# A change to a kernel

A Trainium2 kernel in raw Bass for eight cores. Each change is traced through the code before it is run; then its result is given, and at the end why.

## The inputs

From the reference program:

~~~python
D_MODEL = 1024
BATCH = 16
SEQ = 256
DEPTH = 4
DEC_BATCH = 8
DEC_SEQ = 1024
PAST_LEN = 256
GRID_W = 64
N_HEADS = 8
N_KV_HEADS = 2
HEAD_DIM = 64
GQA_GROUP = N_HEADS // N_KV_HEADS
ATTN_W = N_HEADS * HEAD_DIM
KV_W = N_KV_HEADS * HEAD_DIM
POOL_WINDOWS = (2, 4, 8, 16)
N_POOL_GROUPS = 4
POOL_W = D_MODEL // 2
POOL_GROUP_W = POOL_W // N_POOL_GROUPS
MIX_W = ATTN_W + POOL_W
IN_W = ATTN_W + 2 * KV_W + POOL_W
D_FF = 2816
CONV_W = 3
WINDOW = 128
BLOCK = 128
ROPE_BASE = 10000.0
LN_EPS = 1e-5
DEEPNORM_ALPHA = (2 * DEPTH) ** 0.25
DEEPNORM_BETA = (8 * DEPTH) ** -0.25
ATTN_SCALE = HEAD_DIM ** -0.5
NEG_INF = -1e30
def setup_inputs(seed: int = 0) -> dict:
    key = jax.random.key(seed)
    ks = jax.random.split(key, 24)
    f32 = jnp.float32
    def nrm(k, shape, scale):
        return jax.random.normal(k, shape, f32) * scale
    x_prompt = nrm(ks[0], (BATCH, SEQ, D_MODEL), 1.0)
    x_sample = nrm(ks[1], (DEC_BATCH, DEC_SEQ, D_MODEL), 1.0)
    cache_k = nrm(ks[2], (DEC_BATCH, DEPTH, PAST_LEN, N_KV_HEADS, HEAD_DIM), 1.0)
    cache_v = nrm(ks[3], (DEC_BATCH, DEPTH, PAST_LEN, N_KV_HEADS, HEAD_DIM), DEEPNORM_BETA)
    c = nrm(ks[4], (DEC_BATCH, D_MODEL), 1.0)
    c_ctx = nrm(ks[5], (D_MODEL,), 1.0)
    w_mod = nrm(ks[6], (DEPTH, D_MODEL, 6 * D_MODEL), 0.5 * D_MODEL ** -0.5)
    b_mod = nrm(ks[7], (DEPTH, 6 * D_MODEL), 0.01)
    cols = jnp.arange(IN_W)
    v_cols = (cols >= ATTN_W + KV_W) & (cols < ATTN_W + 2 * KV_W)
    w_in = nrm(ks[8], (DEPTH, D_MODEL, IN_W), D_MODEL ** -0.5) * jnp.where(v_cols, DEEPNORM_BETA, 1.0)
    attn_sink = nrm(ks[9], (DEPTH, N_HEADS), 0.5)
    w_pool = nrm(ks[10], (DEPTH, N_POOL_GROUPS, POOL_GROUP_W, POOL_GROUP_W), POOL_GROUP_W ** -0.5)
    pool_scale = 1.0 + nrm(ks[11], (DEPTH, POOL_W), 0.1)
    w_out = nrm(ks[12], (DEPTH, MIX_W, D_MODEL), DEEPNORM_BETA * MIX_W ** -0.5)
    ln1_g = 1.0 + nrm(ks[13], (DEPTH, D_MODEL), 0.05)
    ln1_b = nrm(ks[14], (DEPTH, D_MODEL), 0.02)
    w_up = nrm(ks[15], (DEPTH, D_MODEL, 2 * D_FF), D_MODEL ** -0.5)
    conv_w = jnp.array([0.0, 1.0, 0.0], f32)[None, :, None] + nrm(ks[16], (DEPTH, CONV_W, 2 * D_FF), 0.3)
    conv_b = nrm(ks[17], (DEPTH, 2 * D_FF), 0.02)
    w_down = nrm(ks[18], (DEPTH, D_FF, D_MODEL), DEEPNORM_BETA * D_FF ** -0.5)
    ln2_g = 1.0 + nrm(ks[19], (DEPTH, D_MODEL), 0.05)
    ln2_b = nrm(ks[20], (DEPTH, D_MODEL), 0.02)
    return {'x_prompt': x_prompt, 'x_sample': x_sample, 'cache_k': cache_k, 'cache_v': cache_v,
            'c': c, 'c_ctx': c_ctx, 'w_mod': w_mod, 'b_mod': b_mod, 'w_in': w_in,
            'attn_sink': attn_sink, 'w_pool': w_pool, 'pool_scale': pool_scale, 'w_out': w_out,
            'ln1_g': ln1_g, 'ln1_b': ln1_b, 'w_up': w_up, 'conv_w': conv_w, 'conv_b': conv_b,
            'w_down': w_down, 'ln2_g': ln2_g, 'ln2_b': ln2_b}
~~~

## The kernel

This version passes the check below. Parts that the changes do not touch are left out, as marked.

~~~python
from contextlib import ExitStack
import numpy as np
import concourse.bass as bass
import concourse.mybir as mybir
from concourse.bass_utils import run_bass_kernel_spmd
F32 = mybir.dt.float32
BF16 = mybir.dt.bfloat16
AF = mybir.ActivationFunctionType
ALU = mybir.AluOpType
DEPTH = 4
D = 1024
NTOK = 1536
# ... lines 13 to 17 left out
HALF_PAIRS = (14, 8)
# ... lines 19 to 35 left out
    def up(self, key, by=1):
        self.n += by
        self.at[key] = self.n
        return self.h, by
class Dry:
    def then_inc(self, h, by):
        return self
    def matmul(self, *a, **k):
        return self
# ... lines 45 to 51 left out
    def wait_ge(self, sem, key):
        if not self.real:
            return
        v = sem.at[key]
        if v > self.met.get(sem.name, 0):
            self.met[sem.name] = v
            self.op.wait_ge(sem.h, v)
def seg(name):
    return (0, 512, 2, 256, 0) if name == 'P' else (512, 1024, 1, 1024, 1)
def skewed(units, nst, reverse=True):
    out = []
    for step in range(len(units) + nst - 1):
        for k in (range(nst - 1, -1, -1) if reverse else range(nst)):
            n = step - k
            if 0 <= n < len(units):
                out.append((k, n, units[n]))
    return out
class Plan:
# ... lines 70 to 85 left out
        self.A, self.B, self.U = [], [], []
# ... lines 87 to 112 left out
    def layer(self, l, pinned):
# ... lines 114 to 116 left out
        units = [('q', 0, 'P'), ('q', 1, 'P'), ('k', 0, 'P'), ('kvp', 0, 'P'), ('k', 0, 'S'),
# ... lines 118 to 123 left out
        for k, n, (kind, c, sg) in skewed(units, 4):
# ... lines 125 to 129 left out
            elif k == 0 or (k == 3 and (kind == 'p' or (kind in 'qk' and sg == 'S'))):
                seq.append((kind, c, sg, k, self.slot()))
                self.used(*((n, l) for n, u in (('wq', ('q', 3, 'S')), ('wpp', ('p', 3, 'P')), ('wkv', ('vs', 0, 'S'))) if k == 0 and u == (kind, c, sg)))
            elif k == 1 and kind not in ('mod', 'kc'):
# ... lines 134 to 140 stand in the diff
            for j in (i - 1, i, i + 1):
# ... lines 142 to 154 stand in the diff
        up, npc, j0 = [], 0, 0
        for hf in range(2):
            first = 2 if hf == 0 else 1
            groups = [list(range(first))] + [[jp] for jp in range(first, HALF_PAIRS[hf] // 2)]
# ... lines 159 to 201 left out
    def layer_norm(self, l, which, keys):
        self.pos += 2
        for tb in range(3):
# ... lines 205 to 207 left out
            for c in range(8):
                if tb < 2:
                    self.used()
                self.affines.append((self.pos + (0.1 if tb < 2 else 0.7), (l, which, tb, c)))
def build_program():
# ... lines 213 to 222 stand in the diff
    ident_d = dt("ident", [128, 128], F32, kind="ExternalInput").ap()
    masks_d = dt("masks", [128, 1024], F32, kind="ExternalInput").ap()
    ecf_d = dt("ecf", [128, 256], F32, kind="ExternalInput").ap()
    w_mod = dt("w_mod", [DEPTH, 12, 128, 4096], F32, kind="ExternalInput").ap()
# ... lines 227 to 237 left out
    plan = Plan()
    st = ExitStack()
    with st:
        def sb(n, s, d):
            return st.enter_context(nc.sbuf_tensor(n, s, d))
        xT = sb("xT", [128, 8, NTOK], F32)
        hT = sb("hT", [128, 8, NTOK], BF16)
        vecs = sb("vecs", [128, V_ROWS], F32)
        ropeC = sb("ropeCs", [128, 1024], F32)
        ropeS = sb("ropeSs", [128, 1024], F32)
        rperm = sb("rperms", [128, 128], F32)
        identb = sb("identb", [128, 128], BF16)
# ... lines 250 to 261 stand in the diff
        ring = [sb("ring%d" % i, [128, 4096], BF16) for i in range(NS)]
        wpool = [sb("wpool%d" % i, [128, 4, 128], BF16) for i in range(2)]
        lnm = sb("lnm", [128, 512], F32)
        lnq = sb("lnq", [128, 512], F32)
# ... lines 266 to 272 stand in the diff
        def carve(nwords, dtype, shape=()):
            a = cur[0]
            cur[0] += nwords
            assert cur[0] <= UW, cur[0]
            v = U[:, a:a + nwords]
            if dtype == BF16:
                v = v.bitcast(BF16)
            if len(shape) == 2:
# ... lines 281 to 291 stand in the diff
        dTt = [carve(512, BF16) for _ in range(2)]
# ... lines 293 to 300 stand in the diff
        tgS = [carve(1024, F32) for _ in range(2)]
        taP, tgP = carve(512, F32), carve(512, F32)
# ... lines 303 to 306 left out
        def gated_before(j, sg):
            if sg == 'P':
                return (None if j < 2 else j - 2 if j < 5 else j - 1), 'P'
# ... lines 310 to 317 stand in the diff
        for n in names:
            sems[n] = Sem(n)
            sems[n].h = st.enter_context(nc.semaphore("s_" + n))
        class S:
# ... lines 322 to 329 stand in the diff
        xinsem = [S.xin0, S.xin1, S.xin2]
        wpsem = [S.wpool0, S.wpool1]
# ... lines 332 to 347 left out
        def ring_free(key):
# ... lines 349 to 361 left out
            if kind == 'dn1':
                return S.downmm, (l, 2 * key[2] + 1, 'S')
# ... lines 364 to 369 stand in the diff
                    e.wait_ge(ringsem[plan.at['mod', 0, 1]], ('mod', 0, 1))
                for c in (0, 4):
                    e.op.dma_start(xT[:, c:c + 4, tb * 512:(tb + 1) * 512], xv[:, c:c + 4, tb * 512:(tb + 1) * 512]).then_inc(*xinsem[tb].up(c, 16))
            e.op.dma_start(rperm[:], rperm_d).then_inc(*S.const.up(0, 16))
            e.op.dma_start(ecf[:], ecf_d).then_inc(*S.const.up(1, 16))
# ... lines 375 to 383 stand in the diff
                    e.op.dma_start(nv_out[b, l].rearrange("(k p) d -> p k d", p=128), kvst[:, 2 * b:2 * b + 2, 128:256]).then_inc(*S.kvo.up((l, b), 16))
            for tb in range(3):
# ... lines 386 to 390 left out
        def gpsimd_program(e):
            def const():
                e.op.dma_start(identb[:], ident_d).then_inc(*S.constb.up(0, 16))
                e.op.dma_start(maskb[:].rearrange("p a b -> p (a b)"), masks_d).then_inc(*S.constb.up('all', 16))
# ... lines 395 to 403 stand in the diff
                    if l >= 2:
                        e.wait_ge(S.poolmm, (l - 2, 3, 'P'))
# ... lines 406 to 425 left out
            def gate(l, j, sg):
                c0, n, _, _, _ = seg(sg)
# ... lines 428 to 452 left out
        def tensor_program(e):
            held = {b: () for b in range(8)}
            def claim(banks, *freed):
                for b in banks:
                    for sem, key in held[b]:
                        e.wait_ge(sem, key)
                    held[b] = freed
# ... lines 460 to 473 left out
            def feat(s, sg, lhs, rhs):
                c0, n, _, _, _ = seg(sg)
# ... lines 476 to 487 left out
            def stage_a(l):
                wq, wkv, wpp = rw(('wq', l)), wkv_of(l), rw(('wpp', l))
                for kind, c, sg, k, s in plan.A[l]:
                    if kind == 'mod':
                        mods(0, c)
                    elif k == 0:
# ... lines 494 to 513 left out
                        elif kind == 'vs':
                            claim(two(s), (S.evict, (l, 'vs', 0, 'S')))
                            ringed(('wkv', l))
                            pv8 = flat(s).rearrange("p (a b) -> p a b", a=8)
# ... lines 518 to 521 left out
                        else:
                            claim(two(s), (S.evict, (l, 'kvp', 0, 'P')))
                            ringed(('wkv', l))
                            pv4 = flat(s).rearrange("p (a b) -> p a b", a=4)
# ... lines 526 to 529 left out
                    elif k == 3 and kind == 'p':
# ... lines 531 to 533 left out
                        e.wait_ge(S.win, (l, c, sg, 'd'))
                        for h in range(n // 512):
                            m = e.op.matmul(ps[:, 2 * s + h, :], wpool[l % 2][:, c, :], dTt[0 if sg == 'P' else 1][:, h * 512:(h + 1) * 512], True, True)
                        m.then_inc(*S.poolmm.up((l, c, sg)))
                    elif k == 3:
                        claim(two(s), (S.rope, (l, kind, c, 1, 1)))
                        e.wait_ge(S.const, 'all')
                        e.wait_ge(S.evict, (l, kind, c, 'S'))
                        for h in range(2):
                            m = e.op.matmul(ps[:, 2 * s + h, :], rperm[:], q32[h], True, True)
# ... lines 544 to 554 stand in the diff
                            e.wait_ge(S.evict, (l, 'k', 0, 'P'))
                        else:
                            for c in range(4):
# ... lines 558 to 583 stand in the diff
                    c0 = tb * 512
                    sb0 = 0 if tb % 2 == 0 else 2
                    for step in range(10):
                        if step >= 2:
# ... lines 588 to 590 left out
                            e.wait_ge(S.ysq, (l, which, tb, dc))
                            e.op.matmul(ps[:, sb0, :], ones[:], ybf[dc % 2][:], dc == 0, dc == 7)
                            e.op.matmul(ps[:, sb0 + 1, :], ones[:], ysq[dc % 2][:], dc == 0, dc == 7).then_inc(*S.stat.up((l, which, tb, dc)))
# ... lines 594 to 603 left out
            def stage_c(l):
                def ready(tb, dc):
# ... lines 606 to 609 left out
                    last = 384 if tb == 0 else (512 + 384 if tb == 1 else 1408)
# ... lines 611 to 614 left out
            def stage_u(l):
                for item in plan.U[l]:
# ... lines 617 to 641 left out
                    else:
                        _, _, dc, dcp, sg, s = item
# ... lines 644 to 649 left out
            def stage_d(l):
                def ready(tb, dc):
                    ringed(('dn2', l, dc // 4))
                    e.wait_ge(S.gated, (l, 21, 'P' if tb == 0 else 'S'))
# ... lines 654 to 660 stand in the diff
                stage_a(l)
                stage_b(l)
                stage_c(l)
                stage_u(l)
# ... lines 665 to 674 stand in the diff
                        continue
                    if k == 0:
                        slot[kind, c, sg] = s
                    elif k == 1 and kind != 'mod':
                        s = slot[kind, c, sg]
                        e.wait_ge(S.proj, (l, kind, c, sg))
                        if kind in 'qk' and sg == 'S':
                            if (l, kind, c) != (l, 'k', 0):
                                e.wait_ge(S.rope, (l, 'k', 0, 1, 2) if c == 0 else (l, 'q', c - 1, 1, 2))
                            e.op.copy(q32[0], ps[:, 2 * s, :])
                            e.op.copy(q32[1], ps[:, 2 * s + 1, :]).then_inc(*S.evict.up((l, kind, c, sg)))
# ... lines 686 to 692 stand in the diff
                            LP = L + 16
                            e.op.copy(p32[:, 0:nseq * LP].rearrange("p (a b) -> p a b", a=nseq)[:, :, 8:8 + L],
                                   flat(s)[:, 0:n].rearrange("p (a b) -> p a b", a=nseq)).then_inc(*S.evict.up((l, kind, c, sg)))
                        elif kind == 'vs':
# ... lines 697 to 736 stand in the diff
                e.wait_ge(S.var, (l, which, tb))
                e.op.activation(lnq[:], lnq[:], AF.Ln, bias=epst[:]).then_inc(*S.rstd.up((l, which, tb, 'ln')))
                e.wait_ge(S.rstd, (l, which, tb, 'ln'))
                e.op.activation(lnq[:], lnq[:], AF.Exp, scale=-0.5).then_inc(*S.rstd.up((l, which, tb)))
# ... lines 741 to 749 left out
            def proj_ln(l, which):
                last = which == 2 and l == DEPTH - 1
# ... lines 752 to 768 left out
            def stage_u(l):
# ... lines 770 to 775 left out
                for item in plan.U[l]:
# ... lines 777 to 788 left out
                    e.op.activation(ta[:, 0:n], ps[:, 2 * s, :] if sg == 'P' else flat(s), AF.Identity,
                                    bias=vcol(V_CB + l * 44 + j), scale=vcol(V_CW + (l * 3 + 1) * 44 + j)).then_inc(*S.tap1.up((l, j, sg, 'a')))
# ... lines 791 to 793 left out
                    e.op.activation(tg[:, 0:n], ps[:, 2 * s + 1, :] if sg == 'P' else flat(s2), AF.Identity,
                                    bias=vcol(V_CB + l * 44 + 22 + j), scale=vcol(V_CW + (l * 3 + 1) * 44 + 22 + j)).then_inc(*S.tap1.up((l, j, sg, 'g')))
                    if sg == 'P' and late:
# ... lines 797 to 802 stand in the diff
            e.wait_ge(S.coef, 'start')
            e.wait_ge(S.xin0, 4)
            for c in range(8):
                e.op.activation(hT[:, c, 0:512], xT[:, c, 0:512], AF.Identity, bias=cf(0, K_B1, 0, c), scale=cf(0, K_A1, 0, c)).then_inc(*S.h0P.up(c))
# ... lines 807 to 812 left out
        def vector_program(e):
# ... lines 814 to 825 left out
            def coef_mid(l):
                par = l % 2
# ... lines 828 to 830 left out
                for c in range(2):
# ... lines 832 to 838 left out
                    e.op.tensor_tensor(coef[:, par, K_B2, c, :], coef[:, par, K_B2, c, :], modsT[par][:, c, 24:32], ALU.add).then_inc(*S.coef.up(('mid', l) if c else ('m0', l)))
            def coef_next(l):
                par = (l + 1) % 2
# ... lines 842 to 844 left out
                for c in range(2):
                    e.op.tensor_scalar(coef[:, par, K_OP1, c, :], modsT[par][:, c, 8:16], 1.0, None, ALU.add).then_inc(*S.coef.up(('o1', l, c)))
                    e.wait_ge(S.coef, ('o1', l, c))
                    e.op.tensor_tensor(coef[:, par, K_A1, c, :], coef[:, par, K_OP1, c, :], g2, ALU.mult)
                    e.op.tensor_tensor(coef[:, par, K_B1, c, :], coef[:, par, K_OP1, c, :], b2, ALU.mult).then_inc(*S.coef.up(('b1', l, c)))
# ... lines 850 to 856 stand in the diff
                for h in range(2):
                    cs = slice(h * 512, (h + 1) * 512)
                    if h:
                        e.wait_ge(S.rope, (l, kind, c, 0, 2))
                    e.op.tensor_tensor(t1, q32[h], ropeC[:, cs], ALU.mult).then_inc(*S.rope.up((l, kind, c, h, 0)))
# ... lines 862 to 868 stand in the diff
                hw = w // 2
                LP = L + 16
                def pv(buf, lo, hi):
                    return buf[:, 0:nseq * LP].rearrange("p (a b) -> p a b", a=nseq)[:, :, lo:hi]
                e.wait_ge(S.evict, (l, 'p', g, sg))
                e.wait_ge(S.const, 'all')
                e.op.tensor_tensor(pv(sA, 1, LP), pv(p32, 1, LP), pv(p32, 0, LP - 1), ALU.add).then_inc(*S.win.up((l, g, sg, 0)))
                step = 0
                src, dst = sA, sB
                lo, hi, sh = 1, LP, 1
                for _ in range(g):
                    e.wait_ge(S.win, (l, g, sg, step))
# ... lines 881 to 883 left out
                    src, dst = dst, src
# ... lines 885 to 890 left out
                if hw > 1:
                    ev2 = ecf[:, eb + 16:eb + 16 + nseq * 8].rearrange("p (a b) -> p a b", a=nseq)
                    e.op.tensor_tensor(pv(src, 8 + L - hw + 1, 8 + L), pv(src, 8 + L - hw + 1, 8 + L), ev2[:, :, 0:hw - 1], ALU.mult).then_inc(*S.win.up((l, g, sg, 'e1')))
                    e.wait_ge(S.win, (l, g, sg, 'e1'))
                di = 0 if sg == 'P' else 1
                if g:
                    e.wait_ge(S.poolmm, (l, g - 1, sg))
                e.op.scalar_tensor_tensor(dTt[di][:, 0:n].rearrange("p (a b) -> p a b", a=nseq), pv(src, 8, 8 + L), 1.0 / w, pv(p32, 8, 8 + L), ALU.mult, ALU.subtract).then_inc(*S.win.up((l, g, sg, 'd')))
            def pads(l, g, sg, prev):
                c0, n, nseq, L, _ = seg(sg)
                LP = L + 16
                pv = p32[:, 0:nseq * LP].rearrange("p (a b) -> p a b", a=nseq)
                if prev:
                    e.wait_ge(S.win, prev)
# ... lines 905 to 924 stand in the diff
                        mods(0, c)
                    elif k == 1 and kind == 'p':
                        pads(l, c, sg, prev)
                        window(l, c, sg)
                        prev = (l, c, sg, 'd')
# ... lines 930 to 949 stand in the diff
                e.op.scalar_tensor_tensor(lnq[:], ps[:, sb0 + 1, :], 1.0 / D, lnq[:], ALU.mult, ALU.subtract).then_inc(*S.var.up((l, which, tb)))
            def centre(l, which, tb, c):
                xv = xT[:, c, tb * 512:(tb + 1) * 512]
                e.wait_ge(S.ysq, (l, which, tb, c))
                e.op.tensor_tensor(xv, xv, lnm[:], ALU.subtract).then_inc(*S.sub.up((l, which, tb, c)))
            def normalise(l, which, tb, c):
# ... lines 956 to 958 left out
                e.op.tensor_tensor(xv, xv, lnq[:], ALU.mult).then_inc(*S.norm.up((l, which, tb, c)))
# ... lines 960 to 966 left out
            def proj_ln(l, which):
                par = l % 2
# ... lines 969 to 988 left out
            def stage_u(l):
                for item in plan.U[l]:
                    if item[1] == 'mod':
                        mods(l + 1, item[2])
                    elif item[1] == 'tile':
                        _, _, j, jA, jm, sg, (s, s2) = item
                        c0, n, nseq, L, _ = seg(sg)
# ... lines 996 to 1000 left out
                        for ag, src, buf, ch in srcs:
# ... lines 1002 to 1007 left out
                            e.op.scalar_tensor_tensor(tv[:, :, 0:L - 1], sv[:, :, 1:L], vcol(cw + 88), tv[:, :, 0:L - 1], ALU.mult, ALU.add).then_inc(*S.conv.up((l, j, sg, ag, 2)))
                    else:
                        _, _, dc, dcp, sg, s = item
                        c0, n, _, _, cond = seg(sg)
# ... lines 1012 to 1015 left out
                        e.op.scalar_tensor_tensor(xv, flat(s)[:, 0:n], cf(l % 2, K_G2P, cond, dc), xv, ALU.mult, ALU.add).then_inc(*S.half.up((l, dc, sg)))
                if l + 1 < DEPTH:
# ... lines 1018 to 1029 stand in the diff
            e.wait_ge(S.coef, 'start')
            e.wait_ge(S.xin1, 4)
            e.wait_ge(S.xin2, 4)
            for c in range(8):
                e.op.tensor_scalar(hT[:, c, 512:1536], xT[:, c, 512:1536], cf(0, K_A1, 1, c), cf(0, K_B1, 1, c), ALU.mult, ALU.add).then_inc(*S.h0S.up(c))
# ... lines 1035 to 1048 left out
        def _(e):
            tensor_program(Lane(e, True))
        @block.scalar
        def _(e):
            scalar_program(Lane(e, True))
        @block.vector
        def _(e):
            vector_program(Lane(e, True))
        @block.gpsimd
        def _(e):
            gpsimd_program(Lane(e, True))
        @block.sync
        def _(e):
            sync_program(Lane(e, True))
    return nc
def _constants():
# ... lines 1065 to 1069 left out
    C = np.zeros((128, 1024), np.float32)
    S = np.zeros((128, 1024), np.float32)
# ... lines 1072 to 1076 left out
        C[p] = np.cos(ang)
        S[p] = np.sin(ang)
    R = np.zeros((128, 128), np.float32)
# ... lines 1080 to 1101 left out
def _run(inputs):
    f = lambda a: np.ascontiguousarray(np.asarray(a, dtype=np.float32))
    x_prompt, x_sample = f(inputs['x_prompt']), f(inputs['x_sample'])
    cache_k, cache_v = f(inputs['cache_k']), f(inputs['cache_v'])
    c, c_ctx = f(inputs['c']), f(inputs['c_ctx'])
    C, S, R, ident, masks, ecf = _constants()
# ... lines 1108 to 1112 left out
        c_ctx.reshape(8, 128)], axis=0)
# ... lines 1114 to 1120 left out
    w_in, w_out, w_up, w_down = f(inputs['w_in']), f(inputs['w_out']), f(inputs['w_up']), f(inputs['w_down'])
    w_q = w_in[:, :, 0:512].reshape(DEPTH, D, 2, 4, 64).transpose(0, 1, 3, 2, 4).reshape(DEPTH, D, 512)
    w_o = np.concatenate([w_out[:, 0:512].reshape(DEPTH, 2, 4, 64, D).transpose(0, 2, 1, 3, 4).reshape(DEPTH, 512, D), w_out[:, 512:]], axis=1)
# ... lines 1124 to 1130 stand in the diff
        'w_out': tiles(w_o, 8, 512), 'w_up': tiles(w_u, 8, 512),
        'w_dn1': tiles(w_down[:, 0:14 * 128], 14, 256), 'w_dn2': tiles(w_down[:, 14 * 128:], 8, 512),
    }
    in_maps = []
    for core in range(8):
        vp = np.zeros((V_ROWS, 128), np.float32)
        vp[:common.shape[0]] = common
# ... lines 1138 to 1144 stand in the diff
    nc = build_program()
    res = run_bass_kernel_spmd(nc, in_maps, core_ids=list(range(8)))
    y_prompt = np.zeros((16, 256, D), np.float32)
# ... lines 1148 to 1150 left out
    for core in range(8):
# ... lines 1152 to 1159 left out
def kernel(**inputs):
    outs, _ = _run(inputs)
    return outs
~~~

## The check

Each version is built for the chip and then run in the instruction-level simulator with its race detector on. The run must end, and the outputs must be finite and agree with the reference within bounds. A version can fail by a data race, a semaphore race, a deadlock, NaN or inf, wrong values, a read of memory that it has not written, or a refusal by the build. The simulator fills memory that was never written with NaN and refuses most reads of bytes that still belong to an earlier tile.

## Change 1, to the kernel above

~~~diff
--- before.py
+++ after.py
@@ -134,7 +134,6 @@
                 seq.append((kind, c, sg, k, None))
         self.A.append(seq)
         pinned -= pin
-        units, acc = [], 0
         qb = [(b * 256 + q * 128, [('P', b * 2 + kb, None) for kb in range(2)]) for b in range(2) for q in range(2)]
         for i in range(8):
             kbl = [('C', kb, None) for kb in range(2)]
@@ -142,13 +141,12 @@
                 if 0 <= j <= 7:
                     kbl.append(('S', j, None if j == i else (0 if j == i - 1 else 1)))
             qb.append((512 + i * 128, kbl))
+        units = []
         for q0, kbl in qb:
-            for kvh in range(2):
-                groups = [kbl[g:g + 2] for g in range(0, len(kbl), 2)]
-                for gi, grp in enumerate(groups):
-                    units.append((q0, kvh, grp, gi == 0, gi == len(groups) - 1, acc % 4))
-                acc += 1
-        self.B.append(skewed(list(enumerate(units)), 4, reverse=False))
+            blocks = [(kvh,) + b + (n == 0, n == len(kbl) - 1) for kvh in range(2) for n, b in enumerate(kbl)]
+            for g in range(0, len(blocks), 2):
+                units.append((q0, blocks[g:g + 2], g + 2 >= len(blocks)))
+        self.B.append(skewed(list(enumerate(units)), 6, reverse=False))
         for h in range(2):
             self.fill(('wo', l, h), pinned)
         self.layer_norm(l, 1, [('wo', l, h) for h in range(2)])
@@ -213,10 +211,10 @@
     nc = bass.Bass("TRN2", target_bir_lowering=False)
     dt = nc.dram_tensor
     x_in = dt("x_in", [D, NTOK], F32, kind="ExternalInput").ap()
-    ck = dt("ck", [DEPTH, 128, 256], F32, kind="ExternalInput").ap()
+    ck = dt("ck", [DEPTH, 128, 512], F32, kind="ExternalInput").ap()
     cv = dt("cv", [DEPTH, 128, 2, 2, 64], F32, kind="ExternalInput").ap()
     vecpack = dt("vecpack", [128, V_ROWS], F32, kind="ExternalInput").ap()
-    sink_d = dt("sink", [DEPTH, 8], F32, kind="ExternalInput").ap()
+    sink_d = dt("sink", [128, DEPTH * 8], F32, kind="ExternalInput").ap()
     ropeC_d = dt("ropeC", [128, 1024], F32, kind="ExternalInput").ap()
     ropeS_d = dt("ropeS", [128, 1024], F32, kind="ExternalInput").ap()
     rperm_d = dt("rperm", [128, 128], F32, kind="ExternalInput").ap()
@@ -250,12 +248,10 @@
         ones = sb("ones", [128, 128], BF16)
         maskb = sb("maskb", [128, 2, 512], BF16)
         ecf = sb("ecfs", [128, 256], F32)
-        sink8 = sb("sink8", [1, 8], F32)
-        sinkf8 = sb("sinkf8", [1, 8], F32)
-        sinkh8 = sb("sinkh8", [1, 8], BF16)
-        sinkl8 = sb("sinkl8", [1, 8], BF16)
-        sinkhl = sb("sinkhl", [33, 1024], BF16)
-        sinkL = [sb("sinkL%d" % i, [33, 128], BF16) for i in range(2)]
+        sinks = sb("sinks", [128, DEPTH * 8], F32)
+        sinkE = sb("sinkE", [128, DEPTH * 8], F32)
+        den = sb("den", [128, 8], F32)
+        rden = sb("rden", [128, 8], F32)
         scT = sb("scT", [128, 8, 2], BF16)
         modsT = [sb("modsT%d" % i, [128, 2, 48], F32) for i in range(2)]
         coef = sb("coef", [128, 2, 12, 2, 8], F32)
@@ -266,7 +262,7 @@
         epst = sb("epst", [128, 1], F32)
         ybf = [sb("ybf%d" % i, [128, 512], BF16) for i in range(2)]
         ysq = [sb("ysq%d" % i, [128, 512], BF16) for i in range(2)]
-        UW = 16128
+        UW = 16600
         U = sb("U", [128, UW], F32)
         ps = st.enter_context(nc.psum_tensor("ps", [128, 8, 512], F32))
         cur = [0]
@@ -281,11 +277,11 @@
                 return v.rearrange("p (a b) -> p a b", a=shape[0])
             return v
         qT = carve(3072, BF16, (4, NTOK))
-        kT = carve(768, BF16)
-        Vb = carve(1536, BF16, (12, 256))
+        kT = carve(1536, BF16, (2, NTOK))
+        Vb = carve(792, BF16, (12, 132))
         poolT = carve(3072, BF16, (4, NTOK))
-        kcT = carve(128, BF16)
-        vcb = carve(256, BF16, (2, 256))
+        kcT = carve(256, BF16, (2, 256))
+        vcb = carve(132, BF16, (2, 132))
         p32 = carve(1040, F32)
         sA = carve(1040, F32)
         sB = carve(1040, F32)
@@ -293,8 +289,8 @@
         q32 = [carve(512, F32) for _ in range(2)]
         t1 = carve(512, F32)
         PT = [carve(512, BF16, (2, 512)) for _ in range(3)]
-        kvst = U[:, cur[0] - 1536:cur[0] - 512].rearrange("p (a b) -> p a b", a=4)
-        rcp = [lnm, lnq]
+        kvst = U[:, cur[0] - 2048:cur[0] - 1024].rearrange("p (a b) -> p a b", a=4)
+        attnq = [carve(256, BF16) for _ in range(2)]
         cur[0] = 0
         mT = carve(14 * 768, BF16, (14, NTOK))
         taS = [carve(1024, F32) for _ in range(2)]
@@ -310,8 +306,8 @@
             return (None, 'S') if j == 0 else (3, 'P') if j == 1 else (j - 2, 'S')
         names = ('const', 'constb', 'ones', 'vecs', 'xin0', 'xin1', 'xin2', 'scT', 'modmm', 'mods', 'coef', 'h0P', 'h0S',
                  'ring0', 'ring1', 'ring2', 'ring3', 'ring4', 'wpool0', 'wpool1', 'snk', 'kvo', 'yo',
-                 'sinkx', 'sinkd', 'vones', 'kcT', 'vcb', 'proj', 'evict', 'rot', 'rope', 'win', 'pads', 'poolmm',
-                 'poolT', 'score', 'prob', 'pv', 'rcpd', 'rcpa', 'attn', 'outmm', 'resid', 'ysq', 'stat', 'mean',
+                 'sinkx', 'vones', 'kzero', 'kcT', 'vcb', 'proj', 'evict', 'rot', 'rope', 'win', 'pads', 'poolmm',
+                 'poolT', 'score', 'prob', 'pv', 'den', 'anorm', 'attnT', 'attn', 'outmm', 'resid', 'ysq', 'stat', 'mean',
                  'var', 'rstd', 'sub', 'norm', 'hA', 'hD', 'xaff', 'upmm', 'tap1', 'conv', 'silu', 'gated', 'downmm',
                  'half')
         sems = {}
@@ -322,8 +318,8 @@
             pass
         (S.const, S.constb, S.ones, S.vecs, S.xin0, S.xin1, S.xin2, S.scT, S.modmm, S.mods, S.coef, S.h0P, S.h0S,
          S.ring0, S.ring1, S.ring2, S.ring3, S.ring4, S.wpool0, S.wpool1, S.snk, S.kvo, S.yo,
-         S.sinkx, S.sinkd, S.vones, S.kcT, S.vcb, S.proj, S.evict, S.rot, S.rope, S.win, S.pads, S.poolmm,
-         S.poolT, S.score, S.prob, S.pv, S.rcpd, S.rcpa, S.attn, S.outmm, S.resid, S.ysq, S.stat, S.mean,
+         S.sinkx, S.vones, S.kzero, S.kcT, S.vcb, S.proj, S.evict, S.rot, S.rope, S.win, S.pads, S.poolmm,
+         S.poolT, S.score, S.prob, S.pv, S.den, S.anorm, S.attnT, S.attn, S.outmm, S.resid, S.ysq, S.stat, S.mean,
          S.var, S.rstd, S.sub, S.norm, S.hA, S.hD, S.xaff, S.upmm, S.tap1, S.conv, S.silu, S.gated, S.downmm,
          S.half) = [sems[n] for n in names]
         ringsem = [S.ring0, S.ring1, S.ring2, S.ring3, S.ring4]
@@ -364,6 +360,7 @@
             return S.outmm, (l, 2, 2, 3 if key[2] == 0 else 7)
         def sync_program(e):
             e.op.dma_start(vecs[:], vecpack).then_inc(*S.vecs.up(8, 16))
+            e.op.dma_start(sinks[:], sink_d).then_inc(*S.snk.up('all', 16))
             xv = x_in.rearrange("(c p) t -> p c t", p=128)
             for tb in range(3):
                 if tb == 1:
@@ -375,9 +372,6 @@
             e.op.dma_start(ropeC[:], ropeC_d).then_inc(*S.const.up(2, 16))
             e.op.dma_start(ropeS[:], ropeS_d).then_inc(*S.const.up('all', 16))
             for l in range(DEPTH):
-                if l:
-                    e.wait_ge(S.sinkx, l - 1)
-                e.op.dma_start(sink8[:], sink_d[l:l + 1, :]).then_inc(*S.snk.up(l, 16))
                 e.wait_ge(S.evict, (l, 'kvp', 0, 'P'))
                 for b in range(2):
                     e.op.dma_start(nk_out[b, l].rearrange("(k p) d -> p k d", p=128), kvst[:, 2 * b:2 * b + 2, 0:128]).then_inc(*S.kvo.up((l, b, 'k'), 16))
@@ -395,9 +389,11 @@
             def cache(l):
                 if l:
                     e.wait_ge(S.outmm, (l - 1, 2, 2, 7))
-                e.op.dma_start(kcT, ck[l]).then_inc(*S.kcT.up(l, 16))
+                e.op.memset(kT[64:128, 0, :], 0.0).then_inc(*S.kzero.up((l, 0)))
+                e.op.memset(kT[0:64, 1, :], 0.0).then_inc(*S.kzero.up(l))
+                e.op.dma_start(kcT.rearrange("p a b -> p (a b)"), ck[l]).then_inc(*S.kcT.up(l, 16))
                 for kvh in range(2):
-                    e.op.dma_start(vcb[:, :, kvh * 192:kvh * 192 + 64], cv[l, :, :, kvh, :]).then_inc(*S.vcb.up(l if kvh else (l, 0), 16))
+                    e.op.dma_start(vcb[:, :, kvh * 66:kvh * 66 + 64], cv[l, :, :, kvh, :]).then_inc(*S.vcb.up(l if kvh else (l, 0), 16))
             def load(key, i, prev):
                 kind, l = key[0], key[1]
                 if kind == 'wq':
@@ -544,11 +540,12 @@
                         m.then_inc(*S.rot.up((l, kind, c)))
             def stage_b(l):
                 e.wait_ge(S.constb, 'all')
-                for k, n, (un, (q0, kvh, grp, first, last, acc)) in plan.B[l]:
-                    h0 = kvh * 64
+                e.wait_ge(S.kzero, l)
+                for k, n, (un, (q0, blocks, last_unit)) in plan.B[l]:
                     sl = 2 + un % 2
+                    acc = q0 // 128 % 2 * 2
                     if k == 0:
-                        claim(tuple(2 * sl + j for j in range(len(grp))), (S.prob, (l, un)))
+                        claim(tuple(2 * sl + j for j in range(len(blocks))), (S.prob, (l, un)))
                         if q0 < 512:
                             for c in range(2):
                                 e.wait_ge(S.evict, (l, 'q', c, 'P'))
@@ -558,26 +555,34 @@
                                 e.wait_ge(S.rope, (l, 'q', c, 1, 2))
                             e.wait_ge(S.rope, (l, 'k', 0, 1, 2))
                             e.wait_ge(S.kcT, l)
-                        for j, (kind, kb, mi) in enumerate(grp):
-                            kap = kcT[:, kb * 128:(kb + 1) * 128] if kind == 'C' else kT[:, (512 if kind == 'S' else 0) + kb * 128:(512 if kind == 'S' else 0) + (kb + 1) * 128]
+                        for j, (kvh, kind, kb, mi, first, last) in enumerate(blocks):
+                            k0 = kb * 128 if kind != 'S' else 512 + kb * 128
+                            keys = kcT[:, kvh, k0:k0 + 128] if kind == 'C' else kT[:, kvh, k0:k0 + 128]
                             bank = 2 * sl + j
                             if mi is not None:
                                 e.op.matmul(ps[:, bank, :], identb[:], maskb[:, mi, :], True, False)
-                            m = e.op.matmul(ps[:, bank, :], kap[h0:h0 + 64, :], qT[h0:h0 + 64, :, q0:q0 + 128], mi is None, True)
+                            m = e.op.matmul(ps[:, bank, :], keys, qT[:, :, q0:q0 + 128], mi is None, True)
                         m.then_inc(*S.score.up((l, un)))
-                    elif k == 1 and kind != 'mod':
-                        if first:
-                            claim((acc,), (S.attn, (l, q0, kvh)))
-                            e.wait_ge(S.sinkd, (l, 'l'))
-                            e.op.matmul(ps[:, acc, :], sinkL[kvh][:], sinkhl[:, kvh * 512:(kvh + 1) * 512], True, False)
-                            e.wait_ge(S.evict, (l, 'kvp', 0, 'P') if q0 < 512 else (l, 'vs', 0, 'S'))
-                            e.wait_ge(S.vones, (l, 1))
-                            e.wait_ge(S.vcb, l)
+                    elif k == 2:
+                        for kvh, kind, kb, mi, first, last in blocks:
+                            if first and kvh == 0:
+                                claim((acc,), (S.attn, (l, q0, 1)))
+                                claim((acc + 1,), (S.anorm, (l, q0)))
+                        e.wait_ge(S.evict, (l, 'kvp', 0, 'P') if q0 < 512 else (l, 'vs', 0, 'S'))
+                        e.wait_ge(S.vones, (l, 1))
+                        e.wait_ge(S.vcb, l)
                         e.wait_ge(S.prob, (l, un))
-                        for j, (kind, kb, mi) in enumerate(grp):
-                            vap = vcb[:, kb, :] if kind == 'C' else Vb[:, (4 if kind == 'S' else 0) + kb, :]
-                            m = e.op.matmul(ps[:, acc, :], vap[:, kvh * 128:(kvh + 1) * 128], PT[un % 3][:, j, :], False, last and j == len(grp) - 1)
+                        for j, (kvh, kind, kb, mi, first, last) in enumerate(blocks):
+                            vals = vcb[:, kb, :] if kind == 'C' else Vb[:, (4 if kind == 'S' else 0) + kb, :]
+                            for h in range(4):
+                                m = e.op.matmul(ps[:, acc + kvh, h * 66:h * 66 + 65], PT[un % 3][:, j, h * 128:(h + 1) * 128],
+                                                vals[:, kvh * 66:kvh * 66 + 65], first and h == 0, last and h == 3)
                         m.then_inc(*S.pv.up((l, un)))
+                    elif k == 4 and last_unit:
+                        e.wait_ge(S.anorm, (l, q0))
+                        for c in range(4):
+                            m = e.op.matmul(ps[:, acc, c * 128:(c + 1) * 128], attnq[q0 // 128 % 2][:, c * 128:(c + 1) * 128], identb[:], True, True)
+                        m.then_inc(*S.attnT.up((l, q0)))
             def proj_ln(l, which, lhs, nk, rhs, ready):
                 n = 0
                 for tb in range(3):
@@ -654,7 +659,7 @@
                 wds = [wd2(l, dq) for dq in range(2)]
                 proj_ln(l, 2, lambda dc: [wds[dc // 4][:, k, (dc % 4) * 128:(dc % 4 + 1) * 128] for k in range(8)], 8,
                         lambda k, a, b: mT[:, k, a:b], ready)
-            e.wait_ge(S.ones, 'all')
+            e.wait_ge(S.ones, 'eps')
             for pc in range(4):
                 mods(0, pc)
             for l in range(DEPTH):
@@ -665,10 +670,6 @@
                 stage_d(l)
         def scalar_program(e):
             def stage_a(l):
-                e.wait_ge(S.snk, l)
-                if l:
-                    e.wait_ge(S.sinkd, (l - 1, 'l8'))
-                e.op.activation(sinkf8[:], sink8[:], AF.Exp).then_inc(*S.sinkx.up(l))
                 slot = {}
                 for kind, c, sg, k, s in plan.A[l]:
                     if kind == 'mod':
@@ -686,7 +687,8 @@
                         elif kind == 'q':
                             e.op.copy(qT[:, 2 * c:2 * c + 2, 0:512], ps[:, 2 * s:2 * s + 2, :]).then_inc(*S.evict.up((l, kind, c, sg)))
                         elif kind == 'k':
-                            e.op.copy(kT[:, 0:512], ps[:, 2 * s, :]).then_inc(*S.evict.up((l, kind, c, sg)))
+                            e.op.copy(kT[0:64, 0, 0:512], ps[0:64, 2 * s, :])
+                            e.op.copy(kT[64:128, 1, 0:512], ps[64:128, 2 * s, :]).then_inc(*S.evict.up((l, kind, c, sg)))
                         elif kind == 'p':
                             c0, n, nseq, L, _ = seg(sg)
                             e.wait_ge(S.pads, (l, c, sg))
@@ -697,40 +699,31 @@
                             pv8 = flat(s).rearrange("p (a b) -> p a b", a=8)
                             e.wait_ge(S.vones, (l, 0))
                             e.op.copy(Vb[:, 4:12, 0:64], pv8[:, :, 0:64])
-                            e.op.copy(Vb[:, 4:12, 192:256], pv8[:, :, 64:128]).then_inc(*S.evict.up((l, kind, c, sg)))
+                            e.op.copy(Vb[:, 4:12, 66:130], pv8[:, :, 64:128]).then_inc(*S.evict.up((l, kind, c, sg)))
                         else:
                             pv4 = flat(s).rearrange("p (a b) -> p a b", a=4)
                             e.op.copy(kvst, pv4)
                             e.op.copy(Vb[:, 0:4, 0:64], pv4[:, :, 128:192])
-                            e.op.copy(Vb[:, 0:4, 192:256], pv4[:, :, 192:256]).then_inc(*S.evict.up((l, kind, c, sg)))
+                            e.op.copy(Vb[:, 0:4, 66:130], pv4[:, :, 192:256]).then_inc(*S.evict.up((l, kind, c, sg)))
                     elif kind == 'p':
                         c0, n, _, _, _ = seg(sg)
                         e.wait_ge(S.poolmm, (l, c, sg))
                         e.op.activation(poolT[:, c, c0:c0 + n], flat(s)[:, 0:n], AF.Identity, scale=vcol(V_PSC + l * 4 + c)).then_inc(*S.poolT.up((l, c, sg)))
             def stage_b(l):
                 e.wait_ge(S.kvo, (l, 1))
-                for k, n, (un, (q0, kvh, grp, first, last, acc)) in plan.B[l]:
+                for k, n, (un, (q0, blocks, last_unit)) in plan.B[l]:
                     if k == 1:
-                        ng = len(grp)
+                        ng = len(blocks)
                         sl = 2 + un % 2
                         e.wait_ge(S.score, (l, un))
                         if un >= 3:
                             e.wait_ge(S.pv, (l, un - 3))
                         e.op.activation(PT[un % 3][:, 0:ng, :], ps[:, 2 * sl:2 * sl + ng, :], AF.Exp, scale=SCALE).then_inc(*S.prob.up((l, un)))
-                    elif k == 3 and last and kvh == 1:
-                        e.wait_ge(S.pv, (l, un))
-                        if q0 > 0:
-                            e.wait_ge(S.attn, (l, q0 - 128, 1))
-                        e.op.activation(rcp[1][0:64, :], ps[0:64, acc, :], AF.Ln).then_inc(*S.rcpa.up((l, q0, 'ln')))
-                        e.wait_ge(S.rcpa, (l, q0, 'ln'))
-                        e.op.activation(rcp[1][0:64, :], rcp[1][0:64, :], AF.Exp, scale=-1.0).then_inc(*S.rcpa.up((l, q0)))
             def head(l, which, tb):
                 sb0 = 0 if tb % 2 == 0 else 2
                 e.wait_ge(S.stat, (l, which, tb, 7))
                 if tb:
                     e.wait_ge(S.norm, (l, which, tb - 1, 7))
-                elif which == 1:
-                    e.wait_ge(S.attn, (l, 1408, 1))
                 e.op.activation(lnm[:], ps[:, sb0, :], AF.Identity, scale=1.0 / D).then_inc(*S.mean.up((l, which, tb, 'm')))
                 e.op.activation(lnq[:], ps[:, sb0, :], AF.Square, scale=1.0 / D).then_inc(*S.mean.up((l, which, tb)))
                 e.wait_ge(S.ones, 'eps')
@@ -797,6 +790,8 @@
                         silu(*late)
                     late = (j, sg)
                 silu(*late)
+            e.wait_ge(S.snk, 'all')
+            e.op.activation(sinkE[:], sinks[:], AF.Exp).then_inc(*S.sinkx.up('all'))
             e.wait_ge(S.vecs, 8)
             for c in range(2):
                 e.op.activation(scT[:, :, c], vecs[:, V_COND + 8 * c:V_COND + 8 * c + 8], AF.Silu).then_inc(*S.scT.up(c))
@@ -850,7 +845,6 @@
                     e.wait_ge(S.coef, ('b1', l, c))
                     e.op.tensor_tensor(coef[:, par, K_B1, c, :], coef[:, par, K_B1, c, :], modsT[par][:, c, 0:8], ALU.add).then_inc(*S.coef.up(('next', l) if c else ('n0', l)))
             def rope(l, kind, c, s):
-                dst = kT[:, 512:1536] if kind == 'k' else qT[:, c, 512:1536]
                 e.wait_ge(S.const, 'all')
                 e.wait_ge(S.evict, (l, kind, c, 'S'))
                 e.wait_ge(S.rot, (l, kind, c))
@@ -862,7 +856,12 @@
                     e.wait_ge(S.rope, (l, kind, c, h, 0))
                     e.op.tensor_tensor(q32[h], ps[:, 2 * s + h, :], ropeS[:, cs], ALU.mult).then_inc(*S.rope.up((l, kind, c, h, 1)))
                     e.wait_ge(S.rope, (l, kind, c, h, 1))
-                    e.op.tensor_tensor(dst[:, cs], t1, q32[h], ALU.add).then_inc(*S.rope.up((l, kind, c, h, 2)))
+                    cd = slice(512 + h * 512, 1024 + h * 512)
+                    if kind == 'q':
+                        e.op.tensor_tensor(qT[:, c, cd], t1, q32[h], ALU.add).then_inc(*S.rope.up((l, kind, c, h, 2)))
+                    else:
+                        e.op.tensor_tensor(kT[0:64, 0, cd], t1[0:64, :], q32[h][0:64, :], ALU.add).then_inc(*S.rope.up((l, kind, c, h, 3)))
+                        e.op.tensor_tensor(kT[64:128, 1, cd], t1[64:128, :], q32[h][64:128, :], ALU.add).then_inc(*S.rope.up((l, kind, c, h, 2)))
             def window(l, g, sg):
                 c0, n, nseq, L, _ = seg(sg)
                 w = (2, 4, 8, 16)[g]
@@ -905,20 +904,10 @@
                 e.op.memset(pv[:, :, 0:8], 0.0)
                 e.op.memset(pv[:, :, LP - 8:LP], 0.0).then_inc(*S.pads.up((l, g, sg)))
             def stage_a(l):
-                e.wait_ge(S.sinkx, l)
                 if l:
                     e.wait_ge(S.outmm, (l - 1, 2, 2, 7))
-                e.op.tensor_copy(sinkh8[:], sinkf8[:]).then_inc(*S.sinkd.up((l, 'h8')))
-                e.wait_ge(S.sinkd, (l, 'h8'))
-                e.op.tensor_tensor(sinkf8[:], sinkf8[:], sinkh8[:], ALU.subtract).then_inc(*S.sinkd.up((l, 'd8')))
-                e.wait_ge(S.sinkd, (l, 'd8'))
-                e.op.tensor_copy(sinkl8[:], sinkf8[:]).then_inc(*S.sinkd.up((l, 'l8')))
-                e.wait_ge(S.sinkd, (l, 'l8'))
-                e.wait_ge(S.ones, 'all')
-                e.op.tensor_copy(sinkhl[0:1, :].rearrange("p (a b) -> p a b", a=8), sinkh8[0:1, :].unsqueeze(2).to_broadcast([1, 8, 128])).then_inc(*S.sinkd.up((l, 'h')))
-                e.op.tensor_copy(sinkhl[32:33, :].rearrange("p (a b) -> p a b", a=8), sinkl8[0:1, :].unsqueeze(2).to_broadcast([1, 8, 128])).then_inc(*S.sinkd.up((l, 'l')))
-                e.op.memset(Vb[:, :, 64:192], 1.0).then_inc(*S.vones.up((l, 0)))
-                e.op.memset(vcb[:, :, 64:192], 1.0).then_inc(*S.vones.up((l, 1)))
+                e.op.memset(Vb.rearrange("p a (k e) -> p a k e", k=2)[:, :, :, 64:66], 1.0).then_inc(*S.vones.up((l, 0)))
+                e.op.memset(vcb.rearrange("p a (k e) -> p a k e", k=2)[:, :, :, 64:66], 1.0).then_inc(*S.vones.up((l, 1)))
                 prev = None
                 for kind, c, sg, k, s in plan.A[l]:
                     if kind == 'mod':
@@ -930,20 +919,26 @@
                     elif k == 3 and kind in 'qk':
                         rope(l, kind, c, s)
             def stage_b(l):
-                for k, n, (un, (q0, kvh, grp, first, last, acc)) in plan.B[l]:
-                    if k == 3 and last:
-                        h0 = kvh * 64
-                        s0 = 64 - h0
-                        if kvh == 0:
-                            e.wait_ge(S.pv, (l, un))
-                            if q0:
-                                e.wait_ge(S.attn, (l, q0 - 128, 0))
-                            e.op.reciprocal(rcp[0][s0:s0 + 64, :], ps[s0:s0 + 64, acc, :]).then_inc(*S.rcpd.up((l, q0)))
-                            e.wait_ge(S.rcpd, (l, q0))
-                        else:
-                            e.wait_ge(S.rcpa, (l, q0))
-                        e.op.tensor_tensor(hT[h0:h0 + 64, 0:4, q0:q0 + 128], ps[h0:h0 + 64, acc, :].rearrange("p (a b) -> p a b", a=4),
-                                        rcp[kvh][s0:s0 + 64, :].rearrange("p (a b) -> p a b", a=4), ALU.mult).then_inc(*S.attn.up((l, q0, kvh)))
+                e.wait_ge(S.sinkx, 'all')
+                for k, n, (un, (q0, blocks, last_unit)) in plan.B[l]:
+                    acc = q0 // 128 % 2 * 2
+                    par = q0 // 128 % 2
+                    sums = ps[:, acc:acc + 2, 0:264].rearrange("p a (h e) -> p a h e", e=66)
+                    if k == 3 and last_unit:
+                        e.wait_ge(S.pv, (l, un))
+                        e.op.tensor_tensor(den[:].rearrange("p (a b) -> p a b", a=2), sums[:, :, :, 64],
+                                           sinkE[:, l * 8:(l + 1) * 8].rearrange("p (a b) -> p a b", a=2), ALU.add).then_inc(*S.den.up((l, q0, 's')))
+                        e.wait_ge(S.den, (l, q0, 's'))
+                        e.op.reciprocal(rden[:], den[:]).then_inc(*S.den.up((l, q0)))
+                        e.wait_ge(S.den, (l, q0))
+                        if q0 >= 256:
+                            e.wait_ge(S.attnT, (l, q0 - 256))
+                        for kvh in range(2):
+                            m = e.op.tensor_tensor(attnq[par].rearrange("p (c k d) -> p c k d", c=4, k=2)[:, :, kvh, :], sums[:, kvh, :, 0:64],
+                                                   rden[:, kvh * 4:kvh * 4 + 4].unsqueeze(2).to_broadcast([128, 4, 64]), ALU.mult).then_inc(*S.anorm.up((l, q0) if kvh else (l, q0, 0)))
+                    elif k == 5 and last_unit:
+                        e.wait_ge(S.attnT, (l, q0))
+                        e.op.tensor_copy(hT[:, 0:4, q0:q0 + 128], ps[:, acc, :].rearrange("p (a b) -> p a b", a=4)).then_inc(*S.attn.up((l, q0, 1)))
             def head(l, which, tb):
                 sb0 = 0 if tb % 2 == 0 else 2
                 e.wait_ge(S.mean, (l, which, tb))
@@ -1018,12 +1013,6 @@
                     coef_next(l)
             e.op.memset(ones[:], 1.0).then_inc(*S.ones.up(0))
             e.op.memset(epst[:], EPSP).then_inc(*S.ones.up('eps'))
-            e.op.memset(sinkhl[:], 0.0).then_inc(*S.ones.up(1))
-            for kvh in range(2):
-                e.op.memset(sinkL[kvh][:], 0.0).then_inc(*S.ones.up(('z', kvh)))
-            e.wait_ge(S.ones, ('z', 1))
-            for kvh in range(2):
-                e.op.memset(sinkL[kvh][:, (1 - kvh) * 64:(2 - kvh) * 64], 1.0).then_inc(*S.ones.up('all' if kvh else ('o', 0)))
             for pc in range(4):
                 mods(0, pc)
             coef_start()
@@ -1124,7 +1113,7 @@
     w_u = w_up.reshape(DEPTH, D, 2, 11, 256).transpose(0, 1, 3, 2, 4).reshape(DEPTH, D, 5632)
     shared = {
         'ropeC': C, 'ropeS': S, 'rperm': R, 'ident': ident, 'masks': masks, 'ecf': ecf,
-        'sink': f(inputs['attn_sink']),
+        'sink': np.ascontiguousarray(np.broadcast_to(f(inputs['attn_sink']).reshape(1, DEPTH * 8), (128, DEPTH * 8))),
         'w_mod': tiles(f(inputs['w_mod']), 8, 512), 'w_q': tiles(w_q, 8, 512)[:, 0], 'w_kv': tiles(w_in[:, :, 512:768], 8, 256)[:, 0],
         'w_p': tiles(w_in[:, :, 768:1280], 8, 512)[:, 0],
         'w_pool': np.ascontiguousarray(f(inputs['w_pool']).transpose(0, 2, 1, 3)).reshape(DEPTH, 128, 512),
@@ -1138,7 +1127,10 @@
         vp[V_COND + 8:V_COND + 16] = c[core].reshape(8, 128)
         m = dict(shared)
         m['x_in'] = np.ascontiguousarray(np.concatenate([x_prompt[2 * core], x_prompt[2 * core + 1], x_sample[core]], axis=0).T)
-        m['ck'] = np.ascontiguousarray(cache_k[core].reshape(DEPTH, 256, 128).transpose(0, 2, 1))
+        ckz = np.zeros((DEPTH, 2, 64, 2, 256), np.float32)
+        for kvh in range(2):
+            ckz[:, kvh, :, kvh, :] = cache_k[core][:, :, kvh, :].transpose(0, 2, 1)
+        m['ck'] = ckz.reshape(DEPTH, 128, 512)
         m['cv'] = np.ascontiguousarray(cache_v[core].reshape(DEPTH, 2, 128, 2, 64).transpose(0, 2, 1, 3, 4))
         m['vecpack'] = np.ascontiguousarray(vp.T)
         in_maps.append(m)
~~~

### Trace

**Step 1. The diff in order.**
- Plan: pairs of blocks per q0 become units across both kvh; six skewed stages replace four.
- DRAM: `ck` is [DEPTH,128,512]; `sink` is [128,32].
- SBUF: sink8, sinkf8, sinkh8, sinkl8, sinkhl and sinkL go; sinks, sinkE, den and rden arrive.
- U: UW is 16600; kT, Vb, kcT and vcb change size; `kvst` moves; rcp goes; attnq arrives.
- Semaphores: sinkd, rcpd and rcpa go; kzero, den, anorm and attnT arrive.
- sync: one sink load. gpsimd: two memsets of kT and a wider kcT load.
- tensor: full 128-row scores, PV in banks acc and acc+1, a transpose at k 4.
- scalar: split kT copies, new Vb columns, sinkE once, no reciprocal.
- vector: split rope output for k, ones columns, normalise at k 3, copy at k 5.
- Host: broadcast sink, zero-padded ck.

**Step 2. Units.** A prompt q0 has 2 key blocks, so 4 pairs of (kvh, block) and 2 units. Sample i=0 has 4 key blocks, 4 units; a middle i has 5, 10 blocks, 5 units, the third straddling kvh 0 and 1; i=7 has 4 units. Every count is even. The block with `first` and kvh 0 always opens the first unit, and there both banks are claimed, so the straddling unit has its bank already.

**Step 3. Can the new stages wait in a ring?** Prompt q0=0 has units 0,1; q0=128 has 2,3; q0=256 has 4,5. At step 6 the tensor queue runs k 2 of unit 4 and waits for `(S.attn, (l, 0, 1))`. The vector queue gives it at k 5 of unit 1, step 6, after k 3 of unit 3, which needs pv 3 (tensor step 5). k 5 needs attnT of q0=0, issued by tensor at k 4 of unit 1, step 5, which needs anorm from vector step 4. No cycle. Scores of unit s wait for prob s-2, done at scalar step s-1; `S.pv, un - 3` is from tensor step un-1. A middle q0 with five units leaves more distance, and the last one drains in the tail steps.

**Step 4. PSUM groups.** PV writes 65 columns at h*66, so 0..262, inside one bank. Only `first and h == 0` starts; it clears the bank's bits, so h=1..3 find clear bits and overwrite, and later blocks add. The Trainium skill's PSUM page gives this idiom for disjoint columns. Column 65 of each group is not written, and `sums[..., 64]` and `0:64` do not read it. The transposes start four times in bank acc, but nothing accumulates across them, and `e.wait_ge(S.anorm, (l, q0))` holds them until the reads of both banks are over. Scalar reads only banks 4..7. Clean.

**Step 5. Values.** Keys have zeros in the other kvh's half: ckz writes `[:, kvh, :, kvh, :]`, partition kvh*64+d, columns kvh*256+t, which matches `kcT[:, kvh, k0:k0+128]`. kT's zero halves come from gpsimd, and `e.wait_ge(S.kzero, l)` precedes the reads. Head order is kvh*4+h in sinkE and in the sums, as w_q's reshape (2,4,64) gives. attnq is laid out (c, kvh, d), so its transpose puts kvh*64+d on partitions, as w_o's permutation wants. Ones stand at columns 64:66 and 130:132; the copies write 0:64 and 66:130, disjoint. The numbers hold together.

**Step 6. Operand legality.** `sums` with den takes one PSUM and one SBUF tensor. Rope's split adds start both inputs at partition 0, or both at 64, so no two quadrants meet. The transposes are plain bf16 matmuls against identb with fp32 output.

**Step 7. den and rden reuse.** For q0=128, k 3 of unit 3 comes at step 6, as k 5 of unit 1 does, but earlier within it, so attnT does not order it after q0=0's reads of rden. The reciprocal first waits for `(S.den, (l, q0, 's'))`, an increment by an add queued behind those reads on the same strict-FIFO engine. With that order the reuse of rden is closed; den's old reader was itself waited for. attnq's parity buffer waits for attnT of q0-256.

**Step 8. U in words.** qT 3072, kT 1536 (4608), Vb 792 (5400), poolT 3072 (8472), kcT 256 (8728), vcb 132 (8860), p32, sA and sB 3120 (11980), dTt 1024 (13004), q32 1024 (14028), t1 512 (14540), PT 1536 (16076), attnq 512 (16588). That is below 16600, so the assert holds.

**Step 9. Where does kvst lie?** `kvst = U[:, cur[0] - 2048:cur[0] - 1024]` runs after PT and before attnq, so cur is 16076 and kvst is words 14028..15052. Before, `cur[0] - 1536:cur[0] - 512` gave PT[0] and PT[1]. Now it is t1 (14028..14540) and PT[0] (14540..15052). The offset 2048 would suit a cur taken after attnq, but the line stands ahead of that carve. So kvst[:, 0:2], the rows of b=0, are t1's bytes.

**Step 10. Is t1 ordered against kvst's users?** Scalar writes `e.op.copy(kvst, pv4)` at the kvp unit. sync waits for `(S.evict, (l, 'kvp', 0, 'P'))` and issues DMAs that read `kvst[:, 2 * b:2 * b + 2, ...]`; for b=0 they read t1's words. In the unit list ('k',0,'S') comes immediately after kvp, and its rope writes `e.op.tensor_tensor(t1, q32[h], ropeC[:, cs], ALU.mult)`. Rope waits for S.const 'all', evict (l,'k',0,'S') and rot. That evict waits for proj and skips its rope wait for k 0; rot waits for const and evict.

None of these follows S.kvo. The only wait on kvo in the printed compute code is scalar's `e.wait_ge(S.kvo, (l, 1))` at the head of stage_b, which protects PT and comes after stage A's ropes are needed. So vector writes t1 while the output DMAs may still be reading those bytes, with nothing between them. A DMA takes about 2 µs to complete by the Trainium skill's DMA page, so real overlap is likely too, and nk_out or nv_out for b=0 could carry rope products.

**Step 11. Remaining places.** sinks are loaded under S.snk and read after `'all'`. `S.ones 'all'` is gone and its printed waiters are replaced. The attn key (l,q0,0) no longer exists; stage_c's ready lines are left out, so whether one names it is not shown. lnm and lnq lose rcp, and with it the removed head wait.

**Step 12. Weighing.** Banks, queues and layout arithmetic close. The open fault is the kvst placement: in layer 0 the kvo DMA's read and the first k rope's write of t1 are unordered on every schedule. A race detector should name it before outputs are compared; wrong cache outputs are the second possibility.

Verdict before the run: it fails with a data race (chance of passing: 5 in 100).

### Result

The version failed with a data race.

~~~text
RaceCondition: Single-core race (core 0)
WRITE(U) without proper synchronization with prior op READ(U) that updates s_kvo to 16, but this WRITE only waited on s_kvo >= 0. The prior op is SDMA packets on HWDGE queue of SP (qSPDynamicHW) engines 0,1,2,3,4,5,6,7,8,9,10,11,12,13,14,15 (#12 on engine 0).
Prior Instruction I-23032 :  SP DMACopy out=[dt.float32@nk_set:[[128, 128], [16384, 2], [1, 128]]] in=[dt.float32@U_set+14028:[[16600, 128], [256, 2], [1, 128]]] queue=qSPDynamicHW mode=Copy oob_is_err=True cce_op=AluOpType.bypass single_packet=False ant_dge_precooked=True  update:S[s_kvo]+=16
Current Instruction I-17347 : DVE TensorTensor out=[dt.float32@U_set+14028:[[16600, 128], [1, 512]]] in=[dt.float32@U_set+13004:[[16600, 128], [1, 512]], dt.float32@ropeCs_set:[[1024, 128], [1, 512]]] op=AluOpType.mult  update:S[s_rope]++1
~~~

## Trying a fix

Steps 9 and 10 found this. The prior READ at `U_set+14028` is SP's `nk_out` DMA on `kvst`; the current DVE WRITE there is rope's `t1`, with `s_kvo >= 0`. Offsets 1536 and 512 return `kvst` to `PT[0]` and `PT[1]`, guarded by `e.wait_ge(S.kvo, (l, 1))`.

~~~diff
--- before.py
+++ after.py
@@ -290,5 +290,5 @@
         t1 = carve(512, F32)
         PT = [carve(512, BF16, (2, 512)) for _ in range(3)]
-        kvst = U[:, cur[0] - 2048:cur[0] - 1024].rearrange("p (a b) -> p a b", a=4)
+        kvst = U[:, cur[0] - 1536:cur[0] - 512].rearrange("p (a b) -> p a b", a=4)
         attnq = [carve(256, BF16) for _ in range(2)]
         cur[0] = 0
~~~

With the cursor at 16076, `kvst` covers words 14540 to 15564, clear of `t1` and `attnq`. Scalar waits for all four output DMAs before it writes `PT`. No count or space total changes. The overlay with `tgS`, `taP` and `tgP` moves only 28 words from the passing kernel's. The remaining risk is a fault in stage B that the early stop hid, in the PSUM groups or the reuse of `rden`; the trace's arithmetic there holds, so a pass is likely. Chance of passing: 84 in 100.

The patched version failed with a data race.

~~~text
RaceCondition: Serialization hazard (Pool instruction with Q7 core 4 writing SBUF partitions 64-79 then Pool instruction with Q7 core 0 writing SBUF partitions 64-79): the earlier instruction is Pool instruction #146 and engine Pool is only synchronized with Pool instructions through #130 when the current instruction issues; two Q7 cores both reading, or both writing, the same 16 SBUF partitions at the same time can corrupt data and hang the Pool engine (seen on trn2 hardware). Make the Pool engine wait for the earlier instruction's completion before it issues the current one.
Earlier instruction:
[cut]
~~~

### A second try, on top of the first

The first fault is gone, and one that it hid shows. Two Pool instructions write partitions 64-79 through different Q7 cores, core 4 and then core 0, while Pool is synchronized only through #130 and the earlier one is #146. The message is cut before it names operands. Cores are counted from the operand's start, so core 0 on 64-79 means a start at partition 64; the only such Pool line printed is change 1's `e.op.memset(kT[64:128, 0, :], 0.0)` in `cache`. The earlier one is likely a 128-partition write in a left-out line. A repair needs a Pool wait or an explicit drain on both sides, or no Pool compute starting at 64. Vector's `stage_a` already waits for `(l - 1, 2, 2, 7)` before its ones, so both `kT` memsets fit there.

~~~diff
--- before.py
+++ after.py
@@ -390,6 +390,4 @@
                 if l:
                     e.wait_ge(S.outmm, (l - 1, 2, 2, 7))
-                e.op.memset(kT[64:128, 0, :], 0.0).then_inc(*S.kzero.up((l, 0)))
-                e.op.memset(kT[0:64, 1, :], 0.0).then_inc(*S.kzero.up(l))
                 e.op.dma_start(kcT.rearrange("p a b -> p (a b)"), ck[l]).then_inc(*S.kcT.up(l, 16))
                 for kvh in range(2):
@@ -907,4 +905,6 @@
                 if l:
                     e.wait_ge(S.outmm, (l - 1, 2, 2, 7))
+                e.op.memset(kT[64:128, 0, :], 0.0).then_inc(*S.kzero.up((l, 0)))
+                e.op.memset(kT[0:64, 1, :], 0.0).then_inc(*S.kzero.up(l))
                 e.op.memset(Vb.rearrange("p a (k e) -> p a k e", k=2)[:, :, :, 64:66], 1.0).then_inc(*S.vones.up((l, 0)))
                 e.op.memset(vcb.rearrange("p a (k e) -> p a k e", k=2)[:, :, :, 64:66], 1.0).then_inc(*S.vones.up((l, 1)))
~~~

Vector has no Q7 cores, so the hazard goes in both directions. The zero halves are disjoint from the halves that scalar and rope write, and tensor still waits for `(S.kzero, l)`. `S.kzero` keeps one producer and the same counts, and the bytes under `mT` are guarded as those of `Vb` are. The new risk is small; what remains is a later layer's fault that this stop hid, or a left-out line that meets the moved memsets. Chance of passing: 86 in 100.

The patched version passed the check.

The runs confirm both cures: the first patch ended the `kvst` race, and the last one, which changed only the two memsets' engine, ended the Pool race; the patched version was not run on a chip. The earlier Pool instruction was a guess at left-out lines, and no run names it. No wait was added. The change keeps its zero halves and gives up only their place on Pool, adding two memsets to vector's queue in each layer.

## Why change 1 failed

The first rule is that a sync DMA's read in flight must be waited for before a compute engine rewrites its bytes; the first message shows it for `kvst` and `t1`. Before the change `kvst` lay on `PT[0]` and `PT[1]`, whose writer follows scalar's wait on kvo.

A chip could be harmed too: the Trainium skill's overview page calls unsynchronised access to the same memory a real hazard, and rope products could reach `nk_out` or `nv_out`. That outcome is not run.

The second rule is about Pool. The memset of `kT[64:128, 0, :]` shifts the cores by 64 partitions, and the wait on outmm before it covers tensor's work, not all earlier Pool work. Before the change `cache` had no Pool compute there, only DMAs. On vector the lanes are not split over Q7 cores.

The trace in hindsight. The forecast of a data race was right for the first run. Steps 9 and 10 decided it: the offset counted from a cur of 16076, then the missing kvo wait before `t1` is written.

The trace missed the second race. Step 5 takes the zero halves from gpsimd and checks the reads after them, but not which Q7 cores write partitions 64 to 127. Step 12's "The open fault is the kvst placement" therefore names one of two. The first try's forecast looked for a hidden fault in stage B, and it lay in `cache`.

Step 11 is false in "its printed waiters are replaced": the tensor wait became `'eps'`, but vector's in stage_a was deleted.

Step 11 also left stage_c's unprinted ready lines open. The patched version's pass settles that doubt for the simulator. Wrong cache outputs, the trace's second possibility, have the same cause as the first race and go with its repair.

To carry over. When a buffer is a slice placed by an offset from a running allocation cursor, recompute in words which tiles it covers after any carve near it changes, and check that each later write to those bytes is ordered after the DMA that reads the slice has finished. When a change adds Pool compute whose operand starts at a different partition from that of other Pool compute, check which Q7 core reaches each 16 partitions, and what orders it after the earlier Pool instructions and before the later ones that reach those partitions through another core.
